# A change to a kernel

A Trainium2 kernel in raw Bass. Each change is traced through the code before it is run; then its result is given, and at the end why.

## The inputs

From the reference program:

~~~python
D_MODEL = 1024
BATCH = 1
SEQ = 256
DEPTH = 1
CHUNK = 64
Q_BLOCK = 128
RWKV_WIDTH = D_MODEL // 2
RWKV_HEAD = 64
RWKV_HEADS = RWKV_WIDTH // RWKV_HEAD
DECAY_LORA = 64
AAA_LORA = 64
GATE_LORA = 128
DIFF_WIDTH = D_MODEL - RWKV_WIDTH
DIFF_HEAD = 64
DIFF_HEADS = DIFF_WIDTH // (2 * DIFF_HEAD)
MEM_LEN = 256
XATTN_HEADS = 4
XATTN_HEAD = D_MODEL // XATTN_HEADS
N_EXPERTS = 32
TOP_K = 4
D_FF = D_MODEL
SWIGLU_LIMIT = 7.0
SWIGLU_ALPHA = 1.702
MOE_BLOCK = 256
NORM_EPS = 1e-5
GN_EPS = 64e-5
RWKV_COL_SIZES = (RWKV_WIDTH, RWKV_WIDTH, RWKV_WIDTH, DECAY_LORA, AAA_LORA, GATE_LORA)
SHIFT_COLS = sum(RWKV_COL_SIZES)
IN_COLS = SHIFT_COLS + 3 * DIFF_WIDTH
kernel_name = "hybrid_rwkv7_diffattn_moe_block"
_drawn_inputs = setup_inputs
def setup_inputs(seed: int = 0) -> dict:
    key = jax.random.key(seed)
    ks = iter(jax.random.split(key, 40))
    L, D, E, F = DEPTH, D_MODEL, N_EXPERTS, D_FF
    nrm = lambda shape, s: jax.random.normal(next(ks), shape, jnp.float32) * s
    ratio = jnp.linspace(0.0, 1.0, RWKV_WIDTH, dtype=jnp.float32)
    return {
        "x": nrm((BATCH, SEQ, D), 1.0),
        "mem": nrm((BATCH, MEM_LEN, D), 1.0),
        "norm1_g": 1.0 + nrm((L, D), 0.02),
        "w_in": nrm((L, D, IN_COLS), D ** -0.5),
        "mu_shift": jax.random.uniform(next(ks), (L, SHIFT_COLS), jnp.float32),
        "w0": (-6.5 + 5.0 * ratio ** 0.9)[None, :] + nrm((L, RWKV_WIDTH), 0.1),
        "w2": nrm((L, DECAY_LORA, RWKV_WIDTH), 0.1 * DECAY_LORA ** -0.5),
        "a0": nrm((L, RWKV_WIDTH), 0.1),
        "a2": nrm((L, AAA_LORA, RWKV_WIDTH), AAA_LORA ** -0.5),
        "g2": nrm((L, GATE_LORA, RWKV_WIDTH), GATE_LORA ** -0.5),
        "k_k": 0.85 + nrm((L, RWKV_WIDTH), 0.02),
        "k_a": 1.0 + nrm((L, RWKV_WIDTH), 0.02),
        "r_k": nrm((L, RWKV_HEADS, RWKV_HEAD), 0.1),
        "lnx_g": 1.0 + nrm((L, RWKV_WIDTH), 0.02),
        "lnx_b": nrm((L, RWKV_WIDTH), 0.02),
        "lam_q1": nrm((L, DIFF_HEAD), 0.1),
        "lam_k1": nrm((L, DIFF_HEAD), 0.1),
        "lam_q2": nrm((L, DIFF_HEAD), 0.1),
        "lam_k2": nrm((L, DIFF_HEAD), 0.1),
        "subln_g": 1.0 + nrm((L, 2 * DIFF_HEAD), 0.02),
        "w_out": nrm((L, D, D), D ** -0.5),
        "norm2_g": 1.0 + nrm((L, D), 0.02),
        "mem_norm_g": 1.0 + nrm((L, D), 0.02),
        "wq_x": nrm((L, D, D), D ** -0.5),
        "wkv_x": nrm((L, D, 2 * D), D ** -0.5),
        "wo_x": nrm((L, D, D), D ** -0.5),
        "norm3_g": 1.0 + nrm((L, D), 0.02),
        "router_w": nrm((L, D, E), D ** -0.5),
        "router_b": nrm((L, E), 0.01),
        "moe_w1": nrm((L, E, D, 2 * F), D ** -0.5),
        "moe_b1": nrm((L, E, 2 * F), 0.01),
        "moe_w2": nrm((L, E, F, D), F ** -0.5),
        "moe_b2": nrm((L, E, D), 0.01),
        "final_g": 1.0 + nrm((D,), 0.02),
    }
def setup_inputs(seed=0):
    import zlib
    import numpy as np
    out = dict(_drawn_inputs(seed))
    spreads = {}
    factors = {'w2': 4.234,
     'k_k': 4.781,
     'k_a': 2.906,
     'lnx_g': 2.67,
     'norm2_g': 5.141,
     'mem_norm_g': 4.244,
     'moe_b1': 38.543,
     'moe_b2': 44.625,
     'final_g': 8.089,
     'norm3_g': 3.971,
     'router_b': 8.0}
    for name, (base, spread) in spreads.items():
        noise = np.random.default_rng([zlib.crc32(name.encode()), seed]).standard_normal(out[name].shape)
        drawn = base * np.exp(spread * noise) if base else spread * noise
        out[name] = __import__('jax').numpy.asarray(drawn.astype(out[name].dtype))
    for name, factor in factors.items():
        out[name] = (out[name] * factor).astype(out[name].dtype)
    return out
~~~

## The kernel

This version passes the check below. Parts that the changes do not touch are left out, as marked.

~~~python
import itertools
from contextlib import ExitStack
import concourse.bass as bass
from concourse import mybir
F32 = mybir.dt.float32
BF16 = mybir.dt.bfloat16
I32 = mybir.dt.int32
U32 = mybir.dt.uint32
ALU = mybir.AluOpType
ACT = mybir.ActivationFunctionType
AX = mybir.AxisListType
P = 128
T = 256
NT = T // P
D = 1024
KC = D // P
RW = 512
NH = 8
NP = NH // 2
HD = 64
# ... lines 21 to 23 left out
E = 32
CH = 32
NCH = T // CH
# ... lines 27 to 29 left out
EPS = 1e-5
# ... lines 31 to 48 left out
BLK = 64
PASSES = T // BLK
ROWS = [("norm1_g", KC), ("mu_shift", SHIFT // P), ("w0", 4), ("a0", 4), ("k_k", 4), ("k_a", 4), ("r_k", 4),
# ... lines 52 to 64 left out
def program(nc, a, out):
    with ExitStack() as ctx:
# ... lines 67 to 69 left out
        def sem(name):
            if name not in sems:
                sems[name] = ctx.enter_context(nc.semaphore(name))
            return sems[name]
# ... lines 74 to 127 left out
        PhiPsi = side(8, NCH, NP, 2 * HD)
        kmT = side(10, KC, T)
        memT = side(3, KC, T)
# ... lines 131 to 133 left out
        St = cut(BK0, NCH, NP, HD)
        RhT = cut(BT0, NP, T)
# ... lines 136 to 148 left out
        sd = cut(P0 + 3072, NP, HD)
# ... lines 150 to 195 left out
        tail = sb("tail", [P, NP, NCH])
        dec = sb("dec", [P, NP, NCH])
# ... lines 198 to 208 left out
        def place(name, bank):
            assert name not in where
            count[bank] += 1
            where[name] = (bank, count[bank])
# ... lines 213 to 234 left out
        for i in range(NT):
            for q in range(4):
                place(f"nat{i}{q}", 2 + q)
        for n in range(NH):
            place(f"LGMH0{n}", 2 + n % 4)
        chunk("in11")
        chunk("in12")
        chunk("kv0")
        for n in range(NH):
            place(f"LGMH1{n}", 2 + n % 4)
        for n in range(2):
            place(f"bo{n}", 4 + n)
        for i in range(NT):
            place(f"MV{i}", 6 + i)
        UNITS = [(0, (0, 1, 2, 3)), (1, (0, 1)), (1, (2, 3))]
        for g in range(4):
            place(f"z1{g}", 2 + g)
        place("sc00", 0)
        place("sc01", 1)
        for nm in ("z2", "z3"):
            for g in range(4):
                place(f"{nm}{g}", 2 + g)
        for i in range(NT):
            place(f"Rh{i}", 6)
            place(f"yz{i}", 7)
        for u in (1, 2):
            place(f"sc{u}0", 0)
            place(f"sc{u}1", 1)
        for u in range(3):
            place(f"at{u}", 2)
            place(f"od{u}", 3)
        for c in range(NCH - 1):
            place(f"PP{c}", (4, 5, 6, 7)[c % 4])
        for i in range(NT):
            place(f"Y{i}0", 0)
# ... lines 270 to 277 stand in the diff
            place(f"odT{i}", 2 + i)
        chunk("kv3")
        chunk("kv4")
        chunk("kv5")
        for i in range(NT):
            place(f"ynT{i}", 2 + i)
        for n in range(4):
            chunk(f"out{n}")
        chunk("kv6")
        for n in range(4):
            place(f"h1T{n}", 2 + n)
        for n in range(4):
            chunk(f"wq{n}")
        for n in range(XH // 2):
            for i in range(NT):
                place(f"xs{n}{i}", 2 + 2 * n + i)
        chunk("kv7")
        for n in range(XH // 2):
            for i in range(NT):
                place(f"xp{n}{i}", (6, 4)[n] + i)
        for n in range(XH // 2):
            for m in range(2):
                place(f"xo{n}{m}", (2, 6)[n] + m)
        for n in range(3):
            chunk(f"wo{n}")
        for i in range(NT):
            place(f"wo3{i}", i)
        where["wo3"] = where["wo31"]
        place("h2T01_0", 2)
        place("h2T01_1", 4)
        place("h2T2", 3)
        place("h2T3_0", 5)
        place("h2T3_1", 2)
        place("logit0", 6)
        place("logit1", 7)
# ... lines 313 to 315 left out
        def begin(pe, name):
            b, k = where[name]
            if k > 1:
                pe.wait_ge(drained[b], k - 1)
            return ps[:, b, :]
        def done(ins, name):
            ins.then_inc(filled[where[name][0]], 1)
        def product(eng, name):
            b, k = where[name]
            eng.wait_ge(filled[b], k)
            return ps[:, b, :]
        def drain(ins, name):
            ins.then_inc(drained[where[name][0]], 1)
        def taken(eng, name):
            b, k = where[name]
            eng.wait_ge(drained[b], k)
# ... lines 332 to 343 left out
        def _(sp):
            sp.dma_start(prm[:, :], a["rows"]).then_inc(sem("rows_in"), 16)
# ... lines 346 to 357 left out
            def released(n, half=1):
# ... lines 359 to 361 left out
                elif t == 1 and half == 0:
                    sp.wait_ge(sem("between_used"), 3 * e + 3)
                elif half == 0:
# ... lines 365 to 368 left out
            for n, (w, part) in enumerate(PRE_CHUNKS.values()):
# ... lines 370 to 390 left out
                if n == 2:
                    sp.dma_start(memT.rearrange("p k t -> p (k t)"), a["mem_turned"]).then_inc(sem("memT_in"), 16)
# ... lines 393 to 460 left out
        def _(pool):
# ... lines 462 to 478 left out
            link(g.memset(keep[:, 0:T:CH], 0.0))
            link(g.memset(masks[:, :, :], 1.0))
            for m in range(4):
                v = masks[:, m, :].rearrange("p (c t) -> p c t", t=CH)
                link(g.affine_select(out=v, in_=v, compare_op=ALU.is_ge, fill=0.0, base=0,
                                     pattern=[[-CH, P // CH], [0, CH]], channel_multiplier=1))
                link(g.affine_select(out=v, in_=v, compare_op=ALU.is_ge, fill=0.0, base=CH - 1 if m else SUB - 1,
                                     pattern=[[CH, P // CH], [0, CH]], channel_multiplier=-1))
# ... lines 487 to 490 left out
                else:
                    link(g.affine_select(out=v, in_=v, compare_op=ALU.is_ge, fill=0.0, base=-SUB,
                                         pattern=[[0, P // CH], [1, CH]], channel_multiplier=0))
# ... lines 494 to 520 left out
        def _(act):
# ... lines 522 to 583 left out
            for i in range(NT):
                for q in range(2):
                    copy(Lsb[:, i, q:NH:2, :], f"L{i}{q}", lambda v: v.rearrange("p (h k) -> p h k", h=NP))
                    taken(act, f"L{i}{q}")
# ... lines 588 to 611 left out
                copy(Z1[:, q // 2, 4 * (q % 2):4 * (q % 2) + 4, :], f"z1{q}", four)
            def exps(u):
                i, heads = UNITS[u]
                act.wait_ge(sem("dmax_ready"), u + 1)
                w = P * (i + 1)
                for c in range(2):
                    src = ps[:, where[f"sc{u}{c}"][0], :]
                    for m, hh in enumerate(heads):
                        col = 8 * u + 4 * c + m
                        ins = s.activation(soft[u][:, c, m * w:(m + 1) * w], src[:, m * w:(m + 1) * w], ACT.Exp, scale=DSCALE,
                                           bias=dst_[:, col:col + 1], accum_out=dst_[:, 32 + col:33 + col])
                        if m < len(heads) - 1:
                            link(ins)
                    drain(ins, f"sc{u}{c}")
                    taken(act, f"sc{u}{c}")
                act.sem_inc(sem("dexp_ready"), 1)
            def head_outputs(u):
                i, heads = UNITS[u]
                n0, nh = heads[0], len(heads)
                copy(odn[:, i, n0 * P:(n0 + nh) * P], f"od{u}", lambda v: v[:, 0:nh * P])
                taken(act, f"od{u}")
                for hh in heads:
                    link(s.activation(osq[:, :], odn[:, i, hh * P:(hh + 1) * P], ACT.Square,
                                      accum_out=st[:, 8 + 4 * i + hh:9 + 4 * i + hh]))
            for q in range(4):
                copy(Z2[:, q // 2, 4 * (q % 2):4 * (q % 2) + 4, :], f"z2{q}", four)
            act.wait_ge(sem("lam_sum_ready"), 1)
            s.activation(lam[:, 2:4], lam[:, 0:2], ACT.Exp).then_inc(sem("lam_exp_ready"), 1)
            exps(0)
            copy(Y0[:, 0, :], "yz0")
            exps(1)
            taken(act, "bo1")
            copy(atT[0][:, :], "at0")
            for c in range(4):
# ... lines 646 to 654 stand in the diff
            act.sem_inc(sem("osq_ready"), 1)
            act.wait_ge(sem("osr_ready"), 1)
            for i in range(NT):
                for hh in range(DH):
                    link(s.activation(odn[:, i, hh * P:(hh + 1) * P], odn[:, i, hh * P:(hh + 1) * P], ACT.Copy,
                                      scale=st[:, 8 + 4 * i + hh:9 + 4 * i + hh]))
            act.sem_inc(sem("odn_ready"), 1)
            copy(kmT[:, 2:4, :], "kv1", two)
            copy(kmT[:, 4:6, :], "kv2", two)
            act.wait_ge(sem("sub_gain_ready"), 1)
            for i in range(NT):
                o = product(act, f"odT{i}")
                drain(s.activation(xT[:, NP:KC, i * P:(i + 1) * P], four(o), ACT.Copy, scale=lam[:, 5:6]), f"odT{i}")
            act.wait_ge(sem("centred_ready"), 1)
            for hh in range(NH):
                link(s.activation(ysq[:, :], Yn[:, 0, hh * HD:(hh + 1) * HD], ACT.Square, accum_out=st[:, 16 + hh:17 + hh]))
            act.sem_inc(sem("ysq_ready"), 1)
            copy(kmT[:, 6:8, :], "kv3", two)
            for m in range(2):
                copy(vm[:, :, m * WCOL:(m + 1) * WCOL], f"kv{4 + m}", two)
            o = four(product(act, "ynT1"))
            for j in range(NP):
                r = ROW["lnx_g"] + j
                ins = s.activation(xT[:, j, P:T], o[:, j, :], ACT.Identity, scale=prm[:, r:r + 1], bias=prm[:, r + 4:r + 5])
                if j < NP - 1:
                    link(ins)
            drain(ins, "ynT1")
            act.wait_ge(sem("h_ready"), 1)
            sumsq(h, 4)
            copy(vm[:, :, 2 * WCOL:3 * WCOL], "kv6", two)
            for m in range(4):
                copy(qx[:, 2 * m:2 * m + 2, :], f"wq{m}", two)
            for m in range(XH // 2):
                for i in range(NT):
# ... lines 689 to 762 left out
        def _(pe):
# ... lines 764 to 771 left out
            def turned_parts(label, src, before=lambda k: None):
                w = weights(label)
                o = begin(pe, label)
                for q in range(2):
                    for k in range(KC):
                        if q == 0:
                            before(k)
                        ins = t.matmul(o[:, q * T:(q + 1) * T], w[:, k, q * P:(q + 1) * P], src[:, k, :],
                                       start=(k == 0), stop=(k == KC - 1))
                        if k == KC // 2 - 1:
                            yield
                    if q == 0:
                        yield
                done(ins, label)
                yield
            def turned(label, src, before=lambda k: None):
                for _ in turned_parts(label, src, before):
                    pass
            def natural(label, src, before=lambda i: None):
                w = weights(label)
                o = begin(pe, label)
# ... lines 793 to 797 left out
                done(ins, label)
            def turn4(name, srcs):
                o = begin(pe, name)
                for q, v in enumerate(srcs):
                    ins = t.transpose(o[:, q * P:(q + 1) * P], v, ident[:, :])
                done(ins, name)
# ... lines 804 to 806 left out
            def factors(nm, diag):
                pe.wait_ge(sem(f"{nm}_diag_ready"), 1)
                o = begin(pe, f"{nm}_factors")
                for i in range(NT):
                    ins = t.matmul(o[:, i * P:(i + 1) * P], ones[:, :], diag[:, i, :], start=True, stop=True)
                done(ins, f"{nm}_factors")
# ... lines 813 to 817 left out
            turned("in2", gx, first_parts)
            parts = turned_parts("in3", gx)
            next(parts)
            next(parts)
# ... lines 822 to 824 left out
            turned("in6", gx)
            factors("mem", mdiag)
            pe.wait_ge(sem("xT_ready"), 1)
            turned("in0", xT)
            pe.wait_ge(sem("kksq_ready"), 1)
            pe.wait_ge(sem("const_ready"), 1)
            o = begin(pe, "ksum")
            for j in range(NP):
                ins = t.matmul(o[0:NH, 0:T], hsel[:, j, :], t2[:, j, :], start=(j == 0), stop=(j == NP - 1))
            done(ins, "ksum")
            turned("in1", xT)
# ... lines 836 to 838 left out
            for m in range(2):
                for nm, lo, hi, lw_, rhs in (("lw", 0, 64, lora, 12), ("la", 64, 128, lora, 12), ("lg", 0, 128, g2s, 13)):
                    o = begin(pe, f"{nm}{m}")
# ... lines 842 to 844 left out
                    done(ins, f"{nm}{m}")
            turned("in4", xT)
            pe.wait_ge(sem("knorm_ready"), 1)
            for m in range(2):
                o = begin(pe, f"kb{m}")
                for q in range(2):
                    ins = t.matmul(o[:, q * T:(q + 1) * T], hselT[:, 2 * m + q, :], krs[0:NH, :], start=True, stop=True)
                done(ins, f"kb{m}")
            for m in (5, 7, 8, 9, 10):
                turned(f"in{m}", xT)
            pe.wait_ge(sem("ab_ready"), 1)
            for i in range(NT):
                tok = slice(i * P, (i + 1) * P)
                oL = [begin(pe, f"L{i}{q}") for q in range(2)]
                for hh in range(NH):
                    j, q = hh // 2, hh % 2
                    rows = slice(q * HD, (q + 1) * HD)
                    ins = t.matmul(oL[q][:, j * P:(j + 1) * P], AR[rows, j, i, 0, :], BT[rows, j, tok], start=True, stop=True)
                    if j == NP - 1:
                        done(ins, f"L{i}{q}")
            pe.wait_ge(sem("ops_ready"), 1)
            for i in range(NT):
                tok = slice(i * P, (i + 1) * P)
# ... lines 868 to 873 left out
            def chunk_products(i):
                tok = slice(i * P, (i + 1) * P)
                for hh in range(NH):
                    j, q = hh // 2, hh % 2
                    rows = slice(q * HD, (q + 1) * HD)
                    ar = AR[rows, j, i, :, :].rearrange("p a b -> p (a b)")
                    o = begin(pe, f"LGMH{i}{hh}")
                    t.matmul(o[:, 0:T], BT[rows, j, tok], ar, start=True, stop=True)
                    done(t.matmul(o[:, T:2 * T], KT[rows, j, tok], ar, start=True, stop=True), f"LGMH{i}{hh}")
# ... lines 883 to 885 left out
            turned("kv0", memT)
            chunk_products(1)
            pe.wait_ge(sem("rk_ready"), 1)
            for m in range(2):
                o = begin(pe, f"bo{m}")
                done(t.matmul(o[:, :], onesbd[:, :], rk[:, 2 * m:2 * m + 2, :].rearrange("p a b -> p (a b)"), start=True, stop=True), f"bo{m}")
            def scores(u):
                i, heads = UNITS[u]
                w = P * (i + 1)
                o = [begin(pe, f"sc{u}{c}") for c in range(2)]
                for m, hh in enumerate(heads):
                    for c in range(2):
                        rows = slice(c * HD, (c + 1) * HD)
                        ins = t.matmul(o[c][:, m * w:(m + 1) * w], qd[rows, hh, i * P:(i + 1) * P], kd[rows, hh, 0:w], start=True, stop=True)
                        if m == len(heads) - 1:
                            done(ins, f"sc{u}{c}")
            def turn_weights(u):
                pe.wait_ge(sem("attn_ready"), u + 1)
                turn4(f"at{u}", [soft[u][:, 0, m * P:(m + 1) * P] for m in range(4)])
            def values(u):
                i, heads = UNITS[u]
                oo = begin(pe, f"od{u}")
                taken(pe, f"at{u}")
                for m, hh in enumerate(heads):
                    for kb in range(i + 1):
                        ins = t.matmul(oo[:, m * P:(m + 1) * P], atT[u % 2][:, (m * (i + 1) + kb) * P:(m * (i + 1) + kb + 1) * P],
                                       vd[:, kb, hh * P:(hh + 1) * P], start=(kb == 0), stop=(kb == i))
                done(ins, f"od{u}")
            for i in range(NT):
                o = begin(pe, f"MV{i}")
                for hh in range(NH):
                    if hh == 0:
                        taken(pe, f"LGMH{i}7")
                        taken(pe, f"LGMH{i}6")
                        taken(pe, f"LGMH{i}5")
                        taken(pe, f"LGMH{i}4")
                        taken(pe, f"nat{i}1")
                    ins = t.matmul(o[:, hh * HD:(hh + 1) * HD], LGMH[:, i, hh, 2 * P:3 * P], Vn[:, i, hh * HD:(hh + 1) * HD],
                                   start=True, stop=True)
                done(ins, f"MV{i}")
            pe.wait_ge(sem("XT_in"), 16 * (P // SUB))
            def pairs(nm, left, right, before):
                for g in range(4):
                    before(g)
                    o = begin(pe, f"{nm}{g}")
# ... lines 931 to 933 left out
                    done(ins, f"{nm}{g}")
            pairs("z1", lambda i, hh: XTb[:, i, hh, :], lambda i, hh: Zr[:, i, hh, :], lambda g: taken(pe, f"MV{g // 2}"))
            for m in range(7, 13):
                taken(pe, f"in{m}")
            scores(0)
            pairs("z2", lambda i, hh: LGMH[:, i, hh, 0:P], lambda i, hh: Z1[:, i, hh, :], lambda g: taken(pe, f"z1{g}"))
            pairs("z3", lambda i, hh: XTb[:, i, hh, :], lambda i, hh: Z2[:, i, hh, :], lambda g: taken(pe, f"z2{g}"))
            for q in range(4):
                taken(pe, f"z3{q}")
            for i in range(NT):
                tok = slice(i * P, (i + 1) * P)
                o = begin(pe, f"Rh{i}")
                for hh in range(NH):
                    j, q = hh // 2, hh % 2
                    ins = t.matmul(o[q * HD:(q + 1) * HD, j * P:(j + 1) * P], Zf[:, i, hh, 0:HD], LGMH[:, i, hh, P:2 * P],
                                   start=True, stop=True)
                done(ins, f"Rh{i}")
                o = begin(pe, f"yz{i}")
                for hh in range(NH):
                    t.matmul(o[:, hh * HD:(hh + 1) * HD], LGMH[:, i, hh, P:2 * P], Zf[:, i, hh, HD:P], start=True, stop=False)
                    ins = t.matmul(o[:, hh * HD:(hh + 1) * HD], LGMH[:, i, hh, 3 * P:4 * P], Vn[:, i, hh * HD:(hh + 1) * HD],
                                   start=False, stop=True)
                done(ins, f"yz{i}")
                if i == 0:
                    scores(1)
            def states(i):
                chunks = [c for c in range(4 * i, 4 * i + 4) if c < NCH - 1]
                os_ = {c: begin(pe, f"PP{c}") for c in chunks}
                for j in range(NP):
                    for step, c, q in itertools.product(range(3), chunks, range(2)):
                        hh = 2 * j + q
                        col = slice(hh * HD, (hh + 1) * HD)
                        r = slice(CH * (c % 4), CH * (c % 4) + CH)
                        at = os_[c][q * HD:(q + 1) * HD, j * P + (HD if step else 0):j * P + (2 * HD if step else HD)]
                        left, right = ((Zf[r, i, hh, 0:HD], Bn[r, i, col]), (Bn[r, i, col], Zf[r, i, hh, HD:P]),
                                       (Kn[r, i, col], Vn[r, i, col]))[step]
                        ins = t.matmul(at, left, right, start=(step < 2), stop=(step != 1),
                                       tile_position=(CH * (c % 4), q * HD))
                        if step == 2 and hh == NH - 1:
                            done(ins, f"PP{c}")
            turn_weights(0)
            states(0)
# ... lines 976 to 1021 stand in the diff
            natural("kv4", memT)
            natural("kv5", memT)
            t.sem_inc(sem("mixers_through"), 1)
            for i in range(NT):
                taken(pe, f"odT{i}")
            for m in range(4):
                natural(f"out{m}", xT, lambda i: pe.wait_ge(sem("yT_ready"), i + 1))
                if m == 2:
                    pe.wait_ge(sem("h_cols_ready"), 2)
                    turn_half("h1", 0, h)
            natural("kv6", memT)
            pe.wait_ge(sem("h_cols_ready"), 4)
            turn_half("h1", 1, h)
            for q in range(4):
                taken(pe, f"h1T{q}")
            for m in range(4):
                turned(f"wq{m}", x2T)
            for m in range(4):
                taken(pe, f"wq{m}")
                taken(pe, f"kv{m}")
            for m in range(XH // 2):
                for i in range(NT):
                    o = begin(pe, f"xs{m}{i}")
                    for q in range(2):
                        for k in range(2):
                            c = 2 * (2 * m + q) + k
                            ins = t.matmul(o[:, q * T:(q + 1) * T], qx[:, c, i * P:(i + 1) * P], kmT[:, c, :], start=(k == 0), stop=(k == 1))
                    done(ins, f"xs{m}{i}")
            natural("kv7", memT)
            for m in range(4, 8):
                taken(pe, f"kv{m}")
            for m in range(XH // 2):
                for i in range(NT):
                    pe.wait_ge(sem("xp_ready"), 2 * m + i + 1)
                    turn4(f"xp{m}{i}", [px[m][:, i, q, kb * P:(kb + 1) * P] for q in range(2) for kb in range(2)])
            for m in range(XH // 2):
                for i in range(NT):
                    taken(pe, f"xp{m}{i}")
                for q in range(2):
                    o = begin(pe, f"xo{m}{q}")
# ... lines 1062 to 1065 left out
                    done(ins, f"xo{m}{q}")
            for m in range(XH // 2):
                for q in range(2):
                    taken(pe, f"xo{m}{q}")
# ... lines 1070 to 1072 left out
            def turn_cols(name, blocks):
                o = begin(pe, name)
                for n, (k, i) in enumerate(blocks):
                    ins = t.transpose(o[:, n * P:(n + 1) * P], h[:, i, k * P:(k + 1) * P], ident[:, :])
                done(ins, name)
# ... lines 1078 to 1082 left out
            def wo3(i, ks):
                o = begin(pe, f"wo3{i}") if 0 in ks else ps[:, where[f"wo3{i}"][0], :]
                for k in ks:
                    ins = t.matmul(o[:, 0:WCOL], oT[:, k, i * P:(i + 1) * P], w[:, k, :], start=(k == 0), stop=(k == KC - 1))
                if KC - 1 in ks:
                    done(ins, f"wo3{i}")
            def router(i, ks):
                if 0 in ks:
                    logits[i] = begin(pe, f"logit{i}")
                for k in ks:
                    ins = t.matmul(logits[i][:, 0:E], x3T[:, k, i * P:(i + 1) * P], rws[:, k, :], start=(k == 0), stop=(k == KC - 1))
                if KC - 1 in ks:
                    done(ins, f"logit{i}")
# ... lines 1096 to 1103 left out
            for i in range(NT):
                taken(pe, f"h2T01_{i}")
            taken(pe, "h2T2")
            router(0, range(0, 6))
            wo3(1, range(2, 3))
            taken(pe, "h2T3_0")
# ... lines 1110 to 1114 left out
            taken(pe, "h2T3_1")
            router(1, range(6, KC))
            pe.wait_ge(sem("mask_ready"), 1)
            pos = begin(pe, "pos")
            t.matmul(pos[:, 0:E], tri[:, :], mask[:, 0, :], start=True, stop=True)
            t.matmul(pos[:, E:2 * E], ones[:, :], mask[:, 0, :], start=True, stop=False)
            for i in range(NT):
                taken(pe, f"wo3{i}")
# ... lines 1123 to 1125 left out
            def bias(it):
                pe.wait_ge(sem("onehot_ready"), it + 1)
                pe.wait_ge(sem("lin_read"), it + 1)
                for b in range(2):
                    for c in range(2):
                        g = slice((2 * b + c) * E, (2 * b + c + 1) * E)
                        t.matmul(ps[c * BLK:(c + 1) * BLK, 4 + b, :], onehot[g, :], b1a[g, :], start=True, stop=False,
                                 tile_position=((2 * b + c) * E, c * BLK), skip_group_check=True)
# ... lines 1134 to 1136 left out
            done(t.matmul(pos[:, E:2 * E], tri[:, :], mask[:, 1, :], start=False, stop=True), "pos")
            most = begin(pe, "most")
            t.matmul(most[0:1, 0:E], ones[:, 0:1], mask[:, 0, :], start=True, stop=False)
            done(t.matmul(most[0:1, 0:E], ones[:, 0:1], mask[:, 1, :], start=False, stop=True), "most")
# ... lines 1141 to 1154 left out
            def scatter():
                for i in range(NT):
                    for c in range(2):
                        rows = slice(c * BLK, (c + 1) * BLK)
                        ins = t.matmul(ps[:, 2 * i + c, :], GT[rows, i * P:(i + 1) * P], yy[rows, :], start=False, stop=False,
                                       skip_group_check=True)
                ins.then_inc(sem("scattered"), 1)
            taken(pe, "pos")
# ... lines 1163 to 1165 left out
            o = begin(pe, "gateT")
            for i in range(NT):
                ins = t.transpose(o[:, i * P:(i + 1) * P], selg[:, i, :], ident[:, :])
            done(ins, "gateT")
# ... lines 1170 to 1284 left out
            for i in range(NT):
                for c in range(2):
                    rows = slice(c * BLK, (c + 1) * BLK)
                    t.matmul(ps[:, 2 * i + c, :], GT[rows, i * P:(i + 1) * P], yy[rows, :], start=False, stop=True,
                             skip_group_check=True).then_inc(sem("sum_ready"), 1)
        @block.vector
        def _(dve):
# ... lines 1292 to 1297 left out
            def dlink(ins, name):
                drain(ins, name)
                taken(dve, name)
            four = lambda x: x.rearrange("p (h k) -> p h k", h=4)
            two = lambda x: x.rearrange("p (a b) -> p a b", a=2)
            def rsqrt(y, x, s1, s2):
                link(v.tensor_scalar(s1, x, -0.5, None, ALU.mult))
                link(v.tensor_scalar(y.bitcast(I32), x.bitcast(I32), -0.5, 1597463007.0, ALU.mult, ALU.add))
                for _ in range(3):
                    link(v.tensor_tensor(s2, y, y, ALU.mult))
                    link(v.tensor_tensor(s2, s2, s1, ALU.mult))
                    link(v.scalar_tensor_tensor(out=y, in0=s2, scalar=1.5, in1=y, op0=ALU.add, op1=ALU.mult))
            def rstd(c0, c1, width, eps):
                x = st[:, c0:c1]
                link(v.tensor_scalar(x, x, 1.0 / width, eps, ALU.mult, ALU.add))
                rsqrt(x, x, wk[:, 0:c1 - c0], wk[:, 32:32 + c1 - c0])
            def spread(nm, c0, diag):
                rstd(c0, c0 + NT, D, EPS)
# ... lines 1316 to 1337 left out
            link(v.tensor_scalar(mu1[:, :], prm[:, ROW["mu_shift"]:ROW["mu_shift"] + 14], -1.0, 1.0, ALU.mult, ALU.add))
            dve.sem_inc(sem("mu_ready"), 1)
            link(v.tensor_scalar(w0h[:, :], prm[:, ROW["w0"]:ROW["w0"] + 8], 0.5, None, ALU.mult))
            dlink(v.tensor_copy(fx[:, :], product(dve, "x_factors")[:, 0:T]), "x_factors")
# ... lines 1342 to 1354 left out
            def shift(m):
# ... lines 1356 to 1358 left out
                for q in range(2):
                    j = 2 * m + q
                    mu = prm[:, ROW["mu_shift"] + j:ROW["mu_shift"] + j + 1]
                    ins = v.scalar_tensor_tensor(out=pT[:, j, 1:T], in0=src[:, q, 0:T - 1], scalar=mu, in1=pT[:, j, 1:T],
                                                 op0=ALU.mult, op1=ALU.add)
                    if q == 0:
                        link(ins)
                dlink(ins, f"in{m}")
# ... lines 1367 to 1376 left out
            scale_turned("mem", memT, "mem_norm_g",
                         lambda k, ins: drain(ins, "mem_factors") if k == KC - 1 else None)
            taken(dve, "mem_factors")
# ... lines 1380 to 1383 left out
            link(v.tensor_scalar(pT[:, 13, :], pT[:, 13, :], 0.5, 0.5, ALU.mult, ALU.add))
# ... lines 1385 to 1392 left out
            dlink(v.tensor_scalar(krs[0:NH, :], o[0:NH, 0:T], 1e-24, None, ALU.max), "ksum")
# ... lines 1394 to 1396 left out
            for m in range(2):
                taken(dve, f"lw{m}")
            link(v.tensor_scalar(lw[:, :, :], lw[:, :, :], 1.0, 0.5 * NEG_EXP_HALF, ALU.add, ALU.mult))
            for j in range(NP):
                ins = v.tensor_tensor_scan(cs[:, j, :], keep[:, :], lw[:, j, :], 0.0, ALU.mult, ALU.add)
            link(ins)
            link(v.tensor_copy(tail[:, :, :], cs[:, :, CH - 1:T:CH]))
# ... lines 1404 to 1406 left out
            cs4 = cs[:, :, :].rearrange("p j (c t) -> p j c t", t=CH)
            t34 = t3[:, :, :].rearrange("p j (c t) -> p j c t", t=CH)
            for m in range(2):
                taken(dve, f"la{m}")
            link(v.tensor_scalar(aa[:, :, :], aa[:, :, :], 0.5, 0.5, ALU.mult, ALU.add))
            for m in range(2):
                o = two(product(dve, f"kb{m}"))
                kv = kk[:, 2 * m:2 * m + 2, :]
                dlink(v.tensor_tensor(kv, o, kv, ALU.mult), f"kb{m}")
# ... lines 1416 to 1422 left out
            for j in range(NP):
                ins = v.tensor_tensor(t34[:, j], tail[:, j, :].unsqueeze(2).to_broadcast([P, NCH, CH]), cs4[:, j], ALU.subtract)
            link(ins)
            dve.sem_inc(sem("rest_ready"), 1)
            for j in range(NP):
                link(v.tensor_scalar(KT[:, j, :], aa[:, j, :], 1.0, pr("k_a", j), ALU.subtract, ALU.mult))
                link(v.scalar_tensor_tensor(out=kT[:, j, :], in0=KT[:, j, :], scalar=1.0, in1=kT[:, j, :], op0=ALU.add, op1=ALU.mult))
# ... lines 1430 to 1466 left out
            for m in range(2):
                o = two(product(dve, f"bo{m}"))
                dlink(v.tensor_tensor(bv[:, 2 * m:2 * m + 2, :], o, vT[:, 2 * m:2 * m + 2, :], ALU.mult), f"bo{m}")
# ... lines 1470 to 1482 left out
            def combine(u):
                i, heads = UNITS[u]
                w = P * (i + 1)
                nh = len(heads)
                dve.wait_ge(sem("dexp_ready"), u + 1)
                for c in range(2):
                    col = 32 + 8 * u + 4 * c
                    link(v.reciprocal(dst_[:, col:col + nh], dst_[:, col:col + nh]))
                col = 32 + 8 * u + 4
                link(v.tensor_scalar(dst_[:, col:col + nh], dst_[:, col:col + nh], lam[:, 4:5], None, ALU.mult))
                for m in range(nh):
                    a0 = soft[u][:, 0, m * w:(m + 1) * w]
                    a1 = soft[u][:, 1, m * w:(m + 1) * w]
                    link(v.tensor_scalar(a0, a0, dst_[:, 32 + 8 * u + m:33 + 8 * u + m], None, ALU.mult))
                    link(v.scalar_tensor_tensor(out=a0, in0=a1, scalar=dst_[:, 36 + 8 * u + m:37 + 8 * u + m], in1=a0,
                                                op0=ALU.mult, op1=ALU.add))
                dve.sem_inc(sem("attn_ready"), 1)
            score_max(0)
            for q in range(4):
                i, h0 = q // 2, 4 * (q % 2)
                o = four(product(dve, f"z3{q}"))
                drain(v.tensor_tensor(Zf[:, i, h0:h0 + 4, :], o, Z1[:, i, h0:h0 + 4, :], ALU.add), f"z3{q}")
            def take_rh(i):
                o = four(product(dve, f"Rh{i}"))
                drain(v.tensor_tensor(RhT[:, :, i * P:(i + 1) * P], o, AR[:, :, i, 1, :], ALU.add), f"Rh{i}")
            take_rh(0)
            dve.wait_ge(sem("lam_exp_ready"), 1)
            link(v.tensor_tensor(lam[:, 4:5], lam[:, 3:4], lam[:, 2:3], ALU.subtract))
            link(v.tensor_scalar(lam[:, 4:5], lam[:, 4:5], -LAMBDA_INIT, None, ALU.add))
            combine(0)
            take_rh(1)
            score_max(1)
            drain(v.tensor_copy(Y0[:, 1, :], product(dve, "yz1")), "yz1")
            combine(1)
            score_max(2)
            def outputs(i):
                for q in range(2):
                    o = product(dve, f"Y{i}{q}")[:, 0:NP * HD].rearrange("p (j k) -> p j k", j=NP)
                    y0 = Y0[:, i, :].rearrange("p (j q k) -> p j q k", j=NP, q=2)[:, :, q, :]
                    yn = Yn[:, i, :].rearrange("p (j q k) -> p j q k", j=NP, q=2)[:, :, q, :]
                    dlink(v.tensor_tensor(yn, o, y0, ALU.add), f"Y{i}{q}")
            def centre(i):
                yv = Yn[:, i, :].rearrange("p (h k) -> p h k", h=NH)
                link(v.reduce_sum(st[:, 40 + 8 * i:48 + 8 * i], yv, AX.X))
                link(v.tensor_scalar(st[:, 40 + 8 * i:48 + 8 * i], st[:, 40 + 8 * i:48 + 8 * i], 1.0 / HD, None, ALU.mult))
                link(v.tensor_tensor(yv, yv, st[:, 40 + 8 * i:48 + 8 * i].unsqueeze(2).to_broadcast([P, NH, HD]), ALU.subtract))
                dve.sem_inc(sem("centred_ready"), 1)
            link(v.memset(St[:, 0, :, :], 0.0))
            dve.sem_inc(sem("S_ready"), 1)
            taken(dve, "PP0")
            link(v.tensor_copy(St[:, 1, :, :], PhiPsi[:, 0, :, HD:P]))
            dve.sem_inc(sem("S_ready"), 1)
            for c in range(1, NCH - 1):
# ... lines 1536 to 1556 stand in the diff
            link(v.reduce_sum(st[:, 24:32], dsq[:, :].rearrange("p (h k) -> p h k", h=NH), AX.X))
            dve.wait_ge(sem("ysq_ready"), 1)
            rstd(16, 32, HD, GN_EPS)
            for i in range(NT):
                yv = Yn[:, i, :].rearrange("p (h k) -> p h k", h=NH)
                link(v.tensor_tensor(yv, yv, st[:, 16 + 8 * i:24 + 8 * i].unsqueeze(2).to_broadcast([P, NH, HD]), ALU.mult))
                dve.sem_inc(sem("yn_ready"), 1)
            o = four(product(dve, "ynT0"))
            for j in range(NP):
                ins = v.tensor_scalar(xT[:, j, 0:P], o[:, j, :], pr("lnx_g", j), pr("lnx_b", j), ALU.mult, ALU.add)
                if j < NP - 1:
                    link(ins)
            dlink(ins, "ynT0")
            for i in range(NT):
                tok = slice(i * P, (i + 1) * P)
                taken(dve, f"ynT{i}")
                link(v.tensor_tensor(xT[:, 0:NP, tok], xT[:, 0:NP, tok], bv[:, :, tok], ALU.add))
                link(v.tensor_tensor(xT[:, 0:NP, tok], xT[:, 0:NP, tok], gT[:, :, tok], ALU.mult))
                dve.sem_inc(sem("yT_ready"), 1)
            def take_half(s, q, dst, g):
                for i in range(NT):
                    nm = f"{s}T{2 * i + q}"
                    o = four(product(dve, nm))
                    drain(v.tensor_tensor(dst[:, 4 * q:4 * q + 4, i * P:(i + 1) * P], o, gbc(g, 4 * q, 4), ALU.mult), nm)
            def residual(w, s, dst, g):
                for m in range(4):
                    o = two(product(dve, f"{w}{m}"))
                    hv = h[:, :, m * WCOL:(m + 1) * WCOL]
                    dlink(v.tensor_tensor(hv, o, hv, ALU.add), f"{w}{m}")
                    dve.sem_inc(sem("h_cols_ready"), 1)
                    if m == 2:
                        take_half(s, 0, dst, g)
                dve.sem_inc(sem("h_ready"), 1)
                take_half(s, 1, dst, g)
            v.memset(yy[:, :], 0.0).then_inc(sem("yy_ready"), 1)
# ... lines 1592 to 1594 left out
            rstd(4, 6, D, EPS)
# ... lines 1596 to 1604 left out
            for m in range(XH // 2):
                for i in range(NT):
                    taken(dve, f"xs{m}{i}")
# ... lines 1608 to 1611 left out
            for m in range(XH // 2):
                for i in range(NT):
# ... lines 1614 to 1619 left out
                    dlink(ins, nm)
# ... lines 1621 to 1626 left out
            for m in range(3):
                o = two(product(dve, f"wo{m}"))
                hv = h[:, :, m * WCOL:(m + 1) * WCOL]
                dlink(v.tensor_tensor(hv, o, hv, ALU.add), f"wo{m}")
                dve.sem_inc(sem("h_cols_ready"), 1)
            last = slice(3 * WCOL, 4 * WCOL)
            def residual_last(i):
                o = product(dve, f"wo3{i}")
                dlink(v.tensor_tensor(h[:, i, last], o[:, 0:WCOL], h[:, i, last], ALU.add), f"wo3{i}")
# ... lines 1636 to 1638 left out
            def rstd_last(i):
                dve.wait_ge(sem("most_squares_ready"), i + 1)
                most, x, y, s2 = (st[:, c + i:c + i + 1] for c in (40, 44, 6, 46))
                link(v.tensor_scalar(x, most, -0.5 / D, -0.5 * EPS, ALU.mult, ALU.add))
                link(v.scalar_tensor_tensor(out=x, in0=st[:, 42 + i:43 + i], scalar=-0.5 / D, in1=x, op0=ALU.mult, op1=ALU.add))
                link(v.tensor_scalar(y.bitcast(I32), x.bitcast(I32), -0.5, 519526879.0, ALU.mult, ALU.add))
                for _ in range(3):
                    link(v.scalar_tensor_tensor(out=s2, in0=y, scalar=y, in1=x, op0=ALU.mult, op1=ALU.mult))
                    link(v.scalar_tensor_tensor(out=y, in0=s2, scalar=1.5, in1=y, op0=ALU.add, op1=ALU.mult))
            def choose(i):
                dlink(v.scalar_tensor_tensor(out=lg[:, i, :], in0=product(dve, f"logit{i}")[:, 0:E], scalar=st[:, 6 + i:7 + i],
                                             in1=rbs[:, :], op0=ALU.mult, op1=ALU.add), f"logit{i}")
# ... lines 1651 to 1664 left out
            dlink(v.scalar_tensor_tensor(out=queue[:, :, :], in0=product(dve, "pos")[:, 0:NT * E].rearrange("p (i e) -> p i e", i=NT),
                                         scalar=1.0, in1=mask[:, :, :], op0=ALU.add, op1=ALU.mult), "pos")
            link(v.tensor_scalar(post[:, :, 0, :], queue[:, :, :], -1.0, None, ALU.add))
# ... lines 1668 to 1670 left out
            dlink(v.reduce_max(rt[0:1, 48:49], product(dve, "most")[0:1, 0:E], AX.X), "most")
            link(v.tensor_scalar(rt[0:1, 49:50], rt[0:1, 48:49], float(BLK), 1.0, ALU.is_gt, ALU.add))
            for k in range(2, PASSES):
                link(v.scalar_tensor_tensor(out=rt[0:1, 49:50], in0=rt[0:1, 48:49], scalar=float(k * BLK), in1=rt[0:1, 49:50],
                                            op0=ALU.is_gt, op1=ALU.add))
# ... lines 1676 to 1685 left out
            for k in range(1, PASSES + 1):
                ins = v.tensor_scalar(post[:, :, k, :], queue[:, :, :], -1.0 - BLK * k, None, ALU.add)
# ... lines 1688 to 1704 left out
            def swiglu(it, e, gg, sg, ac):
# ... lines 1706 to 1711 left out
                v.scalar_tensor_tensor(out=ll[:, :], in0=ll[:, :], scalar=1.0, in1=gg[:, :], op0=ALU.add, op1=ALU.mult)\
# ... lines 1713 to 1742 left out
            for c in range(2):
                cols = slice(c * 512, (c + 1) * 512)
# ... lines 1745 to 1748 left out
            link(v.tensor_scalar(x, st[:, 32:34], -0.5 / D, -0.5 * EPS, ALU.mult, ALU.add))
            link(v.tensor_scalar(y.bitcast(I32), x.bitcast(I32), -0.5, 519526879.0, ALU.mult, ALU.add))
            for _ in range(3):
                link(v.tensor_tensor(s2, y, y, ALU.mult))
                link(v.tensor_tensor(s2, s2, x, ALU.mult))
                link(v.scalar_tensor_tensor(out=y, in0=s2, scalar=1.5, in1=y, op0=ALU.add, op1=ALU.mult))
            dve.sem_inc(sem("out_rstd_ready"), 2)
            for c in range(2):
                cols = slice(c * 512, (c + 1) * 512)
# ... lines 1758 to 1762 left out
def kernel(**inputs):
# ... lines 1764 to 1775 left out
    rows = [_np.asarray(inputs[name]).reshape(n, P) for name, n in ROWS]
    extra = {
        "x_turned": _np.asarray(inputs["x"])[0].reshape(T, KC, P).transpose(2, 1, 0).reshape(P, KC * T),
        "mem_turned": _np.asarray(inputs["mem"])[0].reshape(T, KC, P).transpose(2, 1, 0).reshape(P, KC * T),
        "rows": _np.concatenate(rows, axis=0).T,
# ... lines 1781 to 1793 left out
~~~

## The check

Each version is built for the chip and then run in the instruction-level simulator with its race detector on. The run must end, and the outputs must be finite and agree with the reference within bounds. A version can fail by a data race, a semaphore race, a deadlock, NaN or inf, wrong values, a read of memory that it has not written, or a refusal by the build. The simulator fills memory that was never written with NaN and refuses most reads of bytes that still belong to an earlier tile.

## Change 1, to the kernel above

~~~diff
--- before.py
+++ after.py
@@ -270,8 +270,7 @@
             place(f"Y{i}1", 1)
             for c in range(4 * i, min(4 * i + 4, NCH - 1)):
                 if c:
-                    place(f"S{c}0", 6)
-                    place(f"S{c}1", 7)
+                    place(f"S{c}", 6 + c % 2)
         chunk("kv1", 4)
         chunk("kv2", 5)
         for i in range(NT):
@@ -646,9 +645,9 @@
                 copy(PhiPsi[:, c, :, :], f"PP{c}", four)
             copy(atT[1][:, :], "at1")
             head_outputs(0)
-            exps(2)
             for c in range(4, NCH - 1):
                 copy(PhiPsi[:, c, :, :], f"PP{c}", four)
+            exps(2)
             head_outputs(1)
             copy(atT[0][:, :], "at2")
             head_outputs(2)
@@ -976,46 +975,64 @@
             values(0)
             scores(2)
             turn_weights(1)
+            filler = itertools.chain(turned_parts("kv1", memT), turned_parts("kv2", memT))
+            next(filler)
             states(1)
             values(1)
-            filler = itertools.chain(turned_parts("kv1", memT), turned_parts("kv2", memT))
-            for i in range(NT):
-                oy = [begin(pe, f"Y{i}{q}") for q in range(2)]
-                for c in range(4 * i, 4 * i + 4):
-                    pe.wait_ge(sem("S_ready"), c + 1)
-                    if c == 0:
-                        taken(pe, "Rh0")
-                        taken(pe, "Rh1")
-                    if 0 < c < NCH - 1:
-                        taken(pe, f"PP{c}")
-                        o = [begin(pe, f"S{c}{q}") for q in range(2)]
-                        for j in range(NP):
-                            for q in range(2):
-                                rows = slice(q * HD, (q + 1) * HD)
-                                ins = t.matmul(o[q][rows, j * HD:(j + 1) * HD], PhiPsi[rows, c, j, 0:HD], St[rows, c, j, :],
-                                               start=True, stop=True)
-                                if j == NP - 1:
-                                    done(ins, f"S{c}{q}")
-                        if c == 3:
-                            turn_weights(2)
-                        elif c == 4:
-                            values(2)
-                        else:
-                            next(filler)
-                    r = slice(CH * (c % 4), CH * (c % 4) + CH)
-                    for j in range(NP):
-                        for q in range(2):
-                            rows = slice(q * HD, (q + 1) * HD)
-                            ins = t.matmul(oy[q][r, j * HD:(j + 1) * HD], RhT[rows, j, c * CH:(c + 1) * CH], St[rows, c, j, :],
-                                           start=True, stop=True, tile_position=(q * HD, CH * (c % 4)))
-                            if j == NP - 1 and c % 4 == 3:
-                                done(ins, f"Y{i}{q}")
+            def step(c):
+                pe.wait_ge(sem("S_ready"), c + 1)
+                taken(pe, f"PP{c}")
+                o = begin(pe, f"S{c}")
+                for j in range(NP):
+                    for q in range(2):
+                        rows = slice(q * HD, (q + 1) * HD)
+                        ins = t.matmul(o[rows, j * HD:(j + 1) * HD], PhiPsi[rows, c, j, 0:HD], St[rows, c, j, :],
+                                       start=True, stop=True)
+                done(ins, f"S{c}")
+            oy = [None, None]
+            def read_state(c):
+                i = c // 4
+                pe.wait_ge(sem("S_ready"), c + 1)
+                if c % 4 == 0:
+                    oy[:] = [begin(pe, f"Y{i}{q}") for q in range(2)]
+                r = slice(CH * (c % 4), CH * (c % 4) + CH)
+                for j in range(NP):
+                    for q in range(2):
+                        rows = slice(q * HD, (q + 1) * HD)
+                        ins = t.matmul(oy[q][r, j * HD:(j + 1) * HD], RhT[rows, j, c * CH:(c + 1) * CH], St[rows, c, j, :],
+                                       start=True, stop=True, tile_position=(q * HD, CH * (c % 4)))
+                        if j == NP - 1 and c % 4 == 3:
+                            done(ins, f"Y{i}{q}")
+            step(1)
+            next(filler)
+            taken(pe, "Rh0")
+            taken(pe, "Rh1")
+            read_state(0)
+            read_state(1)
+            step(2)
+            next(filler)
+            read_state(2)
+            step(3)
+            turn_weights(2)
+            next(filler)
+            read_state(3)
+            step(4)
+            values(2)
+            next(filler)
+            read_state(4)
+            step(5)
+            next(filler)
+            read_state(5)
+            step(6)
+            next(filler)
+            read_state(6)
+            read_state(7)
             for _ in filler:
                 pass
+            turned("kv3", memT)
             pe.wait_ge(sem("odn_ready"), 1)
             for i in range(NT):
                 turn4(f"odT{i}", [odn[:, i, m * P:(m + 1) * P] for m in range(4)])
-            turned("kv3", memT)
             for i in range(NT):
                 pe.wait_ge(sem("yn_ready"), i + 1)
                 turn4(f"ynT{i}", [Yn[:, i, m * P:(m + 1) * P] for m in range(4)])
@@ -1536,21 +1553,18 @@
                 taken(dve, f"PP{c}")
                 link(v.tensor_tensor(sd[:, :, :], St[:, c, :, :], dec[:, :, c:c + 1].to_broadcast([P, NP, HD]), ALU.mult))
                 link(v.tensor_tensor(sd[:, :, :], sd[:, :, :], PhiPsi[:, c, :, HD:P], ALU.add))
-                for q in range(2):
-                    rows = slice(q * HD, (q + 1) * HD)
-                    o = product(dve, f"S{c}{q}")[rows, 0:NP * HD].rearrange("p (j k) -> p j k", j=NP)
-                    dlink(v.tensor_tensor(St[rows, c + 1, :, :], o, sd[rows, :, :], ALU.add), f"S{c}{q}")
-                dve.sem_inc(sem("S_ready"), 1)
-                if c == 1:
-                    combine(2)
-                if c == 3:
+                if c == 4:
                     outputs(0)
                 if c == 5:
                     centre(0)
-                if c == 4:
-                    dve.wait_ge(sem("osq_ready"), 1)
-                    rstd(8, 16, P, EPS)
-                    dve.sem_inc(sem("osr_ready"), 1)
+                o = product(dve, f"S{c}")[:, 0:NP * HD].rearrange("p (j k) -> p j k", j=NP)
+                dlink(v.tensor_tensor(St[:, c + 1, :, :], o, sd[:, :, :], ALU.add), f"S{c}")
+                dve.sem_inc(sem("S_ready"), 1)
+                if c == 2:
+                    combine(2)
+            dve.wait_ge(sem("osq_ready"), 1)
+            rstd(8, 16, P, EPS)
+            dve.sem_inc(sem("osr_ready"), 1)
             outputs(1)
             centre(1)
             link(v.tensor_tensor(dsq[:, :], Yn[:, 1, :], Yn[:, 1, :], ALU.mult))
~~~

### Trace

**Step 1. Hunks in order, without judgement.**
- Placement: `S{c}0` (bank 6) and `S{c}1` (bank 7) become one name `S{c}` in bank `6 + c % 2`.
- Scalar queue: `exps(2)` moves from before to after the copies of PP4 to PP6.
- Tensor queue, first part: `filler` is built earlier, and one `next(filler)` stands before `states(1)`.
- Tensor queue, second part: the state loop becomes `step(c)` and `read_state(c)`, unrolled by hand, and `turned("kv3", memT)` moves ahead of the `odT` transposes.
- Vector queue: one add over all 128 partitions replaces two half adds. `outputs(0)` moves to c == 4, `combine(2)` to c == 2, and the `osq_ready` / `osr_ready` block to after the loop.

**Step 2. Bank counts after the placement hunk.** Only the order of the `place` calls matters. The PP line is `place(f"PP{c}", (4, 5, 6, 7)[c % 4])` for c in 0 to 6, so bank 4 holds PP0, PP4; bank 5 holds PP1, PP5; bank 6 holds PP2, PP6; bank 7 holds PP3. The Y and S names follow.
- Bank 6: ..., Rh0, Rh1, PP2, PP6, S2, S4, S6.
- Bank 7: ..., yz0, yz1, PP3, S1, S3, S5.
- Banks 0 and 1: Y00, Y10 and Y01, Y11.

Then come `chunk("kv1", 4)` and `chunk("kv2", 5)`. On the Tensor queue the S order is 1, 2, 3, 4, 5, 6, and PP6 comes from `states(1)`, ahead of `step(2)`. Each bank is therefore taken in its placed order for these names.

**Step 3. Legality of the merged S product.** `step(c)` writes `o[rows, j * HD:(j + 1) * HD]` with rows 0 to 63 for q = 0 and 64 to 127 for q = 1, in 256 columns of one bank. The two halves lie in different quadrants, and each matmul is a complete group with `start=True, stop=True`. The Trainium skill's PSUM page says that `first_mm` clears bits and not data, and only in the quadrants written, so nothing is lost. The Vector add has one PSUM input and one SBUF input, `sd`, all starting at partition 0. This access is sound.

**Step 4. Scalar queue.** The order is now: copies of PP0 to PP3, `at1`, `head_outputs(0)`, copies of PP4 to PP6, `exps(2)`, `head_outputs(1)`, `at2`, `head_outputs(2)`. `exps(2)` waits for `dmax_ready` at 3, which `score_max(2)` supplies before the Vector loop. `combine(2)`, after S_ready for c == 2, waits for `dexp_ready` at 3, which `exps(2)` raises once PP4 to PP6 are copied. Those copies wait on `filled` from `states(1)`. So far the chain needs only that the Tensor queue reaches `states(1)`.

**Step 5. What the first `next(filler)` executes.** Is it a harmless fill while the Scalar queue drains? The printed generator answers:

`w = weights(label)`
`o = begin(pe, label)`
then matmuls for q = 0, k = 0 to 3, and the first `yield` at `k == KC // 2 - 1`, with KC = 8.

The first `next` therefore emits `begin(pe, "kv1")` as well as the matmuls. `begin` is:

`b, k = where[name]`
`if k > 1: pe.wait_ge(drained[b], k - 1)`

It waits until every earlier tenant of kv1's bank has been drained.

**Step 6. Which bank is kv1's, and who is its previous tenant?** The definition of `chunk` is left out, so the meaning of the argument 4 is not printed. The printed lines allow a cross-check against the passing version, whose `next(filler)` for kv1 came inside the loop at c == 1, after `states(1)`.
- In bank 0 or 1, kv1 would follow Y10 or Y11, which the Tensor queue produces only at c = 7. The passing version would have blocked at c = 1.
- In bank 2 or 3, it would follow at2 or od2, emitted at c = 3 and c = 4. That would also have blocked.
- In bank 6 or 7, it would follow S60 or S61, emitted at c = 6. That would have blocked too.

Only banks 4 and 5 remain, which matches the argument 4. In bank 4 the tenant directly ahead of kv1 is PP4; in bank 5 it would be PP5. Both names are placed above the kv1 line.

**Step 7. Run the Tensor queue with numbers.** Let n be PP0's index in bank 4. Then PP4 is n + 1 and kv1 is n + 2. The new order is `turn_weights(0)`, `states(0)`, `values(0)`, `scores(2)`, `turn_weights(1)`, `next(filler)`, `states(1)`.

`states(0)` takes chunks 0 to 3 and fills PP0 to index n. The Scalar queue copies it, and `drained[4]` becomes n. The `next(filler)` line then emits `wait_ge(drained[4], n + 1)`.

Only the drain of PP4 can raise `drained[4]` from n to n + 1. That drain is `copy(PhiPsi[:, c, :, :], f"PP{c}", four)` at c = 4 on the Scalar queue, and `product` there waits for `filled[4]` at n + 1. The filler is `done(ins, "PP4")` inside `states(1)`, with chunks 4 to 6.

`states(1)` stands behind the wait on the same Tensor queue. The Trainium skill allows that engine to pull weight loads ahead, while matmuls start and complete in program order. A matmul of `states(1)` therefore cannot run ahead of a blocked wait in the stream.

**Step 8. Could anything else raise the count?** `drain` increments `drained` by the bank of the named tile. Other bank 4 tenants, such as `z12`, `bo0` and the later `xp10`, are either counted below n already or emitted after this point. The Vector queue for c = 1 reaches `product(dve, "S1")`, which needs `step(1)`, behind the same block. The Scalar queue finishes `head_outputs(0)` and then stands on PP4. Three queues stand still, and no printed line releases them.

**Step 9. Remaining places, briefly.** `kv3` ahead of `odT` changes which waits precede it. Its bank rests on the hidden `chunk`, so nothing is claimed there. The Vector loop's `osq_ready` wait comes after c = 6, and `osq_ready` needs `values(2)`, emitted after `step(4)`; that order would be consistent. `read_state` opens Y00 and Y01 at c = 0 and Y10 and Y11 at c = 4, after `outputs(0)` becomes reachable for names in other counts of the same banks. The Vector queue issues `outputs(0)` at c == 4 before the S4 add, and Y00 is finished by `read_state(3)`, ahead of `step(4)`. None of these is reached before the block.

**Step 10. Weighing.** The early `next(filler)` requires the drain of a PP product that only the next Tensor statements create. The cycle is: Tensor wait on `drained[4]`, Scalar copy of PP4, `filled[4]`, `states(1)` behind the Tensor wait. It holds on every schedule, and no race or wrong value precedes it in the changed code. The forecast is a deadlock.

Verdict before the run: it deadlocks (chance of passing: 3 in 100).

### Result

The version deadlocked.

~~~text
DeadlockException: Deadlock detected!
simulate(): machine quiescent with 33 timeline(s) still parked — deadlock:
  core 0 I-1027: parked on SemWait { wait: SyncWait { sync_type: semaphore, id: 104, ant_name: Some("bank4_filled"), wait_mode: sem_ge_imm, wait_value: Some(14), wait_reg: None }, receive_overhead_ns: 8 }
  core 0 I-1974: parked on SemWait { wait: SyncWait { sync_type: semaphore, id: 112, ant_name: Some("bank4_drained"), wait_mode: sem_ge_imm, wait_value: Some(14), wait_reg: None }, receive_overhead_ns: 29 }
[cut]
~~~

## Trying a fix

Steps 5 to 8 found it. Both waits in the shown part fit them with n = 13: `bank4_drained` at 14 is kv1's `begin`, `bank4_filled` at 14 is the PP4 copy. The early `next(filler)` is the faulty line; it must follow `states(1)`. The message is cut.

~~~diff
--- before.py
+++ after.py
@@ -977,7 +977,7 @@
             turn_weights(1)
             filler = itertools.chain(turned_parts("kv1", memT), turned_parts("kv2", memT))
-            next(filler)
             states(1)
             values(1)
+            next(filler)
             def step(c):
                 pe.wait_ge(sem("S_ready"), c + 1)
~~~

PP4 is now filled before kv1 asks for bank 4, and its copy needs only at1 and od0, both issued earlier. The seven calls still fit the eight yields, and kv2 opens bank 5 after PP5. The later chain, `combine(2)`, `turn_weights(2)`, `values(2)`, `osq_ready`, closes without a cycle. The remaining risk is kv3 ahead of odT, whose bank and weight slot rest on left-out lines; it is likely sound. Chance of passing: 85 in 100.

The patched version passed the check.

The run confirms that the cycle is gone and that the rest of the change passes with it; no hunk was tested alone, and the patched version was not run on a chip. The patch cures the fault and gives up only kv1's start ahead of `states(1)` and `values(1)`; kv1 still starts ahead of `step(1)`. The forecast's "needs only at1 and od0" is too narrow: the Scalar queue must also copy PP0 to PP3 and wait for PP4 itself. Its kv2 bank rests on the left-out `chunk`.

## Why change 1 failed

The rule comes from the code: `place` fixes a tenant's count in its bank, and `begin` waits until the tenant before it is drained. A queue may therefore not begin a tenant ahead of the matmuls of the one placed before it, or of other work that the drain of that one waits for, when it must issue those itself. The original kernel was protected because `filler` first advanced after `states(1)`. A chip would be harmed too (not run): the waits are in the program, and the Trainium skill's page on debugging hangs lists an unsatisfiable set of semaphore waits as a cause.

The trace in hindsight. Steps 5 to 7 decide the case and hold. Step 6 could not read the left-out `chunk` and placed kv1 in bank 4 or 5 by elimination; the message settles bank 4.

Step 9 left the place of `kv3` open. The patched version moves only the early `next(filler)`, to after `values(1)`, so the remaining reordering of the queues, `kv3` ahead of `odT` included, passes the check together with it.

To carry over. When a `begin` moves earlier on the Tensor queue, be it through the `next` of a Python generator or directly, find which tenant is placed just before it in that bank. Check that this tenant's matmuls, and all other Tensor work that its drain waits for, are emitted ahead of that `begin`.
